# A change to a kernel

A Trainium2 kernel in Tile for eight cores. Each change is traced through the code before it is run; then its result is given, and at the end why.

## The inputs

From the reference program:

~~~python
D_MODEL = 1024
BATCH = 1
SEQ = 1024
DEPTH = 1
CHUNK = 64
D_MIX = D_MODEL
CONV_WIDTH = D_MIX // 2
CONV_GROUPS = 8
CONV_K = 3
HGRN_WIDTH = D_MIX - CONV_WIDTH
HGRN_HEADS = 4
HGRN_DK = HGRN_WIDTH // HGRN_HEADS
HGRN_DV = HGRN_WIDTH // HGRN_HEADS
N_PROJ_SLOTS = 7
PROJ_WIDTH = 3 * CONV_WIDTH + 4 * HGRN_WIDTH
MEM_LEN = 256
XATTN_HEADS = 4
XATTN_HEAD_DIM = D_MODEL // XATTN_HEADS
N_GROUPS = 4
EXPERTS_PER_GROUP = 4
N_EXPERTS = N_GROUPS * EXPERTS_PER_GROUP
TOPK_IN_GROUP = 2
D_EXPERT = D_MODEL // 2
EPS = 1e-6
kernel_name = "hymba_conv_hgrn2_xattn_hiermoe_block"
_drawn_inputs = setup_float32
def setup_float32(seed: int = 0) -> dict:
    key = jax.random.key(0)
    ks = jax.random.split(key, 24)
    f32 = jnp.float32
    def nrm(k, shape, scale):
        return jax.random.normal(k, shape, f32) * scale
    def gain(k, shape):
        return 1.0 + 0.02 * jax.random.normal(k, shape, f32)
    return {
        "x": jax.random.normal(ks[0], (BATCH, SEQ, D_MODEL), f32),
        "mem": jax.random.normal(ks[1], (BATCH, MEM_LEN, D_MODEL), f32),
        "mix_norm": gain(ks[2], (DEPTH, D_MODEL)),
        "w_in": nrm(ks[3], (DEPTH, D_MODEL, PROJ_WIDTH), D_MODEL ** -0.5),
        "conv_w": nrm(ks[4], (DEPTH, CONV_K, CONV_WIDTH), CONV_K ** -0.5),
        "hgrn_lb": jax.random.normal(ks[5], (DEPTH + 1, HGRN_WIDTH), f32),
        "hgrn_norm": gain(ks[6], (DEPTH, HGRN_WIDTH)),
        "w_out": nrm(ks[7], (DEPTH, D_MIX, D_MODEL), D_MIX ** -0.5),
        "xattn_norm": gain(ks[8], (DEPTH, D_MODEL)),
        "mem_norm": gain(ks[9], (DEPTH, D_MODEL)),
        "w_q": nrm(ks[10], (DEPTH, D_MODEL, D_MODEL), D_MODEL ** -0.5),
        "w_kv": nrm(ks[11], (DEPTH, D_MODEL, 2 * D_MODEL), D_MODEL ** -0.5),
        "w_o": nrm(ks[12], (DEPTH, D_MODEL, D_MODEL), D_MODEL ** -0.5),
        "ffn_norm": gain(ks[13], (DEPTH, D_MODEL)),
        "w_group": nrm(ks[14], (DEPTH, D_MODEL, N_GROUPS), D_MODEL ** -0.5),
        "b_group": nrm(ks[15], (DEPTH, N_GROUPS), 0.01),
        "w_expert": nrm(ks[16], (DEPTH, D_MODEL, N_EXPERTS), D_MODEL ** -0.5),
        "b_expert": nrm(ks[17], (DEPTH, N_EXPERTS), 0.01),
        "w_gate": nrm(ks[18], (DEPTH, N_EXPERTS, D_MODEL, D_EXPERT), D_MODEL ** -0.5),
        "w_up": nrm(ks[19], (DEPTH, N_EXPERTS, D_MODEL, D_EXPERT), D_MODEL ** -0.5),
        "w_down": nrm(ks[20], (DEPTH, N_EXPERTS, D_EXPERT, D_MODEL), D_EXPERT ** -0.5),
        "final_norm": gain(ks[21], (D_MODEL,)),
    }
def setup_float32(seed=0):
    import zlib
    import numpy as np
    out = dict(_drawn_inputs(seed))
    spreads = {}
    factors = {'hgrn_norm': 3.512,
     'xattn_norm': 7.599,
     'mem_norm': 8.0,
     'ffn_norm': 2.733,
     'b_group': 64.0,
     'b_expert': 24.082,
     'final_norm': 7.539}
    for name, (base, spread) in spreads.items():
        noise = np.random.default_rng([zlib.crc32(name.encode()), seed]).standard_normal(out[name].shape)
        drawn = base * np.exp(spread * noise) if base else spread * noise
        out[name] = __import__('jax').numpy.asarray(drawn.astype(out[name].dtype))
    for name, factor in factors.items():
        out[name] = (out[name] * factor).astype(out[name].dtype)
    return out
def setup_inputs():
    return {k: jnp.asarray(v).astype(jnp.bfloat16) for k, v in setup_float32(0).items()}
~~~

## The kernel

This version passes the check below. Parts that the changes do not touch are left out, as marked.

~~~python
import numpy as np
import concourse.bass as bass
from concourse import mybir
from concourse.replica_groups import get_cc_xor_peer_info
BF = mybir.dt.bfloat16
FH = mybir.dt.float16
F32 = mybir.dt.float32
ALU = mybir.AluOpType
ACT = mybir.ActivationFunctionType
AX = mybir.AxisListType
GROUP = [list(range(8))]
CORES = ("core_a", "core_b", "hbm")
EPS = 1e-6
CAP = 32
TAGS = {
    "t4": "memT0 memT1 h1T EA memin mf0 mf1 h1f hid sil og xs0 xs1 ys0 ys1 x1 x2",
    "t2": "ez uu ff lbt lb oml EDq EDk Xq Xk sg ccs cva wo wq wqT of lbr",
    "t1": "kk kT qT qs vv ks X1 X2 X3 qe ssend yb EL silr disp wdisp wtmp wdT hnr idf",
    "hx": "h1 h1l h2 h3 h3n cvt hidr mh00 mh01 mh10 mh11 gv vw h2T h3T pe pT yT",
    "xys": "lfh qw",
}
TAG_BUFS = {"t4": 8, "t2": 8, "t1": 10, "hx": 4, "xys": 1}
def input_shard_spec():
    return {
        "x": (None, CORES, None),
        "w_q": (None, "hbm", ("core_a", "core_b")),
        "w_o": (None, ("core_a", "core_b"), "hbm"),
        "w_gate": (None, CORES, None, None),
        "w_up": (None, CORES, None, None),
        "w_down": (None, CORES, None, None),
    }
# ... lines 32 to 48 left out
    mats.append(np.eye(128, dtype=np.float16))
# ... lines 50 to 53 left out
def _core_table():
    tab = np.zeros((8, 16), np.float32)
    for c in range(8):
        tab[c, :c] = 1.0
        if c:
            tab[c, 8 + c - 1] = 1.0
    return tab
def kernel(tc, ins, outs):
# ... lines 62 to 64 left out
    head = nc.snap(pid // 2) if hasattr(nc, "snap") else pid // 2
    consts = nc.inline_tensor(_decay_matrices(), "cmats")
    coretab = nc.inline_tensor(_core_table(), "coretab")
    E = mybir.EngineType
    with tc.tile_pool(name="sb", bufs=1) as sb, tc.tile_pool(name="wp", bufs=7) as wp, tc.tile_pool(
        name="ps", bufs=6, space=bass.MemoryType.PSUM
    ) as psp:
# ... lines 72 to 75 left out
        def T(shape, dt, name):
            if name in tags:
                return sb.tile(shape, dt, name=name, tag=tags[name], bufs=TAG_BUFS[tags[name]])
            return sb.tile(shape, dt, name=name)
        def PS(dt=F32):
            return psp.tile([128, 512 if dt == F32 else 1024], dt, name="ps", tag="ps", bufs=6)
        def RES(name):
            return psp.tile([128, 512], F32, name=name, tag="res", bufs=2)
        blall = T([128, 8, 4], F32, "blall")
        Sall = T([128, 8, 512], FH, "Sall")
        cnall = T([128, 8, 2], F32, "cnall")
        uall = T([128, 8, 8], FH, "uall")
        Gall = [T([128, 8, 512], FH, "Gall%d" % i) for i in range(2)]
        VWall = T([128, 8, 1024], FH, "VWall")
# ... lines 90 to 92 left out
        DEP = mybir.DependencyInfo(mybir.DependencyClass.Sync, mybir.DependencyReason.DATA)
        chain = []
        def big(dst, src, behind=None):
            d = nc.sync.dma_start(out=dst, in_=src)
            if behind is not None:
                tc.add_manual_dep(d.ins, behind.name, DEP, reason="leave the queues to the send")
            if len(chain) >= 3:
                tc.add_manual_dep(d.ins, chain[-3].ins.name, DEP, reason="pace the weight loads")
            chain.append(d)
            return d
        V = nc.vector
        A = nc.scalar
        P = nc.gpsimd
# ... lines 106 to 109 left out
        ) as cc:
            sb_, ss_, su_, sg0, sg1, sv_, sx0, sx1, sy0, sy1, sy2, sy3, *rest = cc.sems
            so_, sn_, sf_ = rest[0:4], rest[4], rest[5:]
            def last():
                t = cc.last_trigger
                return t.ins if hasattr(t, "ins") else t
            def bcast(dst, src, sem, pat="R p f -> S p R f", kind="repeat", after=None):
                cc.remote_dma_broadcast_einops(dst, src, remote_sem=sem, **{kind: pat})
                if after is not None:
                    tc.add_manual_dep(last(), after.ins.name, DEP, reason="send behind the weight loads")
                cc.wait_inc(sem, 16, acquire=[dst])
            A.preload_act_table_set("natural_log_exp_and_others")
            xin = T([128, 1024], BF, "xin")
            nc.sync.dma_start(out=xin[:], in_=ins["x"][0])
            rows = {}
            def row(i, n):
                s = ins[n][0:1, :] if len(ins[n].shape) == 2 else ins[n][:].unsqueeze(0)
                rows[i] = sb.tile([128, 1024], BF, name="row%d" % i, tag="row", bufs=3)
                nc.sync.dma_start(out=rows[i][:], in_=s.broadcast_to([128, 1024]))
            row(0, "mix_norm")
            cm = T([128, 8 * 128 + 32], FH, "cm")
            nc.sync.dma_start(out=cm[:], in_=consts[:, :])
            ident = cm[:, 896:1024]
            mask32 = cm[:, 1024:1056]
            win = ins["w_in"][0].rearrange("(k p) c -> p k c", p=128)
            W = {}
            def load_slot(nm, s):
                W[nm] = wp.tile([128, 8, 512], BF, name="w_" + nm, tag="wbig")
                for i in range(2):
                    big(W[nm][:, i * 4 : i * 4 + 4, :], win[:, i * 4 : i * 4 + 4, s * 512 : (s + 1) * 512])
            load_slot("hf", 4)
            lbr = T([128, 2, 512], BF, "lbr")
            for i in range(2):
                nc.sync.dma_start(out=lbr[:, i, :], in_=ins["hgrn_lb"][i : i + 1, :].broadcast_to([128, 512]))
            load_slot("hq", 3)
            load_slot("hi", 5)
            memin = T([128, 2, 1024], BF, "memin")
            big(memin[:], ins["mem"][0].rearrange("(a p) d -> p a d", p=128))
            row(1, "mem_norm")
            wkv = wp.tile([128, 2, 8, 256], BF, name="wkv", tag="wbig")
            kvsrc = ins["w_kv"][0].rearrange("(k p) c -> p k c", p=128)
            big(wkv[:, 0], kvsrc[:, :, bass.ds(head * 256, 256)])
            wq = T([128, 4, 256], BF, "wq")
            big(wq[:], ins["w_q"][0].rearrange("(k p) c -> p k c", p=128))
            load_slot("cc", 1)
            load_slot("cx", 2)
            load_slot("hg", 6)
            hnr = T([128, 512], BF, "hnr")
            nc.sync.dma_start(out=hnr[:], in_=ins["hgrn_norm"][0:1, :].broadcast_to([128, 512]))
            row(2, "xattn_norm")
            cwr = T([12, 128], BF, "cwr")
            nc.sync.dma_start(out=cwr[:], in_=ins["conv_w"][0].rearrange("j (a c) -> (j a) c", c=128))
            load_slot("cb", 0)
            big(wkv[:, 1], kvsrc[:, :, bass.ds(head * 256 + 1024, 256)])
            wo = T([128, 2, 512], BF, "wo")
            big(wo[:], ins["w_o"][0].rearrange("(k p) c -> p k c", p=128))
            wout = [wp.tile([128, 4, 1024], BF, name="wout%d" % i, tag="wbig") for i in range(2)]
            wosrc = ins["w_out"][0].rearrange("(k p) c -> p k c", p=128)
            for i in range(4):
                if i == 3:
# ... lines 170 to 174 left out
            V.memset(epsb[:, 0:1], EPS)
            V.memset(epsb[:, 1:2], 1.0)
            one = epsb[:, 1:2]
            Amat = T([128, 4, 128], FH, "Amat")
            V.memset(Amat[:], 0.0)
            zero = Amat[:].rearrange("p h t -> p (h t)")
            iot = T([128, CAP, 16], FH, "iot")
# ... lines 182 to 189 left out
            MM = nc.tensor.matmul
            def warm(p, n):
                for _ in range(n):
                    MM(p[:], lhsT=zero[:, 0:128], rhs=zero, start=True, stop=True)
            def rstd(src, nm):
                ss = T([128, 1], F32, "ss_" + nm)
                A.activation(junk[:], src, ACT.Square, accum_out=ss[:])
                rs = T([128, 1], F32, "rs_" + nm)
                A.activation(rs[:], ss[:], ACT.Ln, scale=1.0 / 1024, bias=epsb[:, 0:1])
                A.activation(rs[:], rs[:], ACT.Exp, scale=-0.5)
                return ss, rs
            def scaled(src, rs, gi, dst, hh):
                sl = slice(hh * 512, hh * 512 + 512)
                V.scalar_tensor_tensor(dst[:, sl], src[:, sl], rs[:], rows[gi][:, sl], ALU.mult, ALU.mult)
            def tposes(src, n, idn=None, dt=FH):
                pt = PS(dt)
                for k in range(n):
                    nc.tensor.transpose(pt[:, k * 128 : (k + 1) * 128], src(k), ident if idn is None else idn)
                return pt
            def v4(pt, a=0, b=4):
                return pt[:, a * 128 : b * 128].rearrange("p (a b) -> p a b", b=128)
            def evac8(pt, dst, n=8):
                half = n // 2
                A.activation(dst(0, half), v4(pt, 0, half), ACT.Copy)
                V.tensor_copy(dst(half, n), v4(pt, half, n))
            h1f = T([128, 1024], F32, "h1f")
            h1 = T([128, 1024], FH, "h1")
            h1l = T([128, 1024], FH, "h1l")
            h1T = T([128, 2, 8, 128], FH, "h1T")
            pw = PS()
            warm(pw, 9)
            ss1, rs1 = rstd(xin[:], "n1")
            for hh in range(2):
                sl = slice(hh * 512, hh * 512 + 512)
                scaled(xin, rs1, 0, h1f, hh)
                A.activation(h1[:, sl], h1f[:, sl], ACT.Copy)
            for hh in range(2):
                sl = slice(hh * 512, hh * 512 + 512)
# ... lines 228 to 237 left out
            lbt = T([128, 512], F32, "lbt")
            lb = T([128, 512], F32, "lb")
            oml = T([128, 512], F32, "oml")
            V.tensor_tensor(lbt[:], lbr[:, 1, :], lbr[:, 0, :], ALU.subtract)
            V.tensor_scalar(lbt[:], lbt[:], 43.0, None, ALU.min)
            A.activation(lbt[:], lbt[:], ACT.Exp)
            A.activation(lbt[:], lbt[:], ACT.Ln, bias=one)
            A.activation(lb[:], lbt[:], ACT.Exp, scale=-1.0)
            V.tensor_scalar(oml[:], lb[:], -1.0, 1.0, ALU.mult, ALU.add)
            V.tensor_scalar(irr[:, 1:2], irr[:, 0:1], 1.0 / 16, None, ALU.mult)
            def proj(nm, n=2, p=None):
                p = PS() if p is None else p
                for i in range(n):
                    for k in range(8):
                        MM(p[:], lhsT=h1T[:, i, k, :], rhs=W[nm][:, k, :],
                           start=(i == 0 and k == 0), stop=(i == n - 1 and k == 7))
                return p
            zf = proj("hf")
            zq = proj("hq")
            zv = proj("hi", 1)
            ez = T([128, 512], F32, "ez")
            uu = T([128, 512], F32, "uu")
            ff = T([128, 512], F32, "ff")
            V.tensor_scalar(ez[:], zf[:], -43.0, None, ALU.max)
            A.activation(ez[:], ez[:], ACT.Exp, scale=-1.0)
            A.activation(ez[:], ez[:], ACT.Ln, bias=one)
            A.activation(ez[:], ez[:], ACT.Exp, scale=-1.0)
            qs = T([128, 512], FH, "qs")
            V.tensor_copy(qs[:], zq[:])
            V.tensor_tensor(uu[:], oml[:], ez[:], ALU.mult)
            V.tensor_tensor(ff[:], uu[:], lb[:], ALU.add)
            kk = T([128, 512], FH, "kk")
            P.tensor_tensor(kk[:], oml[:], uu[:], ALU.subtract)
            A.activation(ff[:], ff[:], ACT.Ln)
            rsm = [rstd(memin[:, 0, :], "m0")[1]]
            lfh = T([128, 2, 512], FH, "lfh")
            V.tensor_copy(lfh[:, 0, :], ff[:])
            V.tensor_tensor(lfh[:, 1, :], ff[:], lfh[:, 0, :], ALU.subtract)
            vv = T([128, 512], FH, "vv")
            A.activation(vv[:], zv[:], ACT.Copy)
            memT = [T([128, 8, 256], FH, "memT0")]
            mf, mh = [], []
            def mem_scale(a):
                mf.append(T([128, 1024], F32, "mf%d" % a))
                mh.append([T([128, 1024], FH, "mh%d0" % a)])
                for hh in range(2):
                    sl = slice(hh * 512, hh * 512 + 512)
                    scaled(memin[:, a, :], rsm[a], 1, mf[a], hh)
                    A.activation(mh[a][0][:, sl], mf[a][:, sl], ACT.Copy)
            def mem_tpose(a, lo):
                pt = tposes(lambda k: mh[a][lo][:, k * 128 : (k + 1) * 128], 8)
                V.tensor_copy(memT[lo][:, :, a * 128 : a * 128 + 128], v4(pt, 0, 8))
            EA = T([128, 4, 512], FH, "EA")
            blast = T([128, 4], F32, "blast")
            def decay(h):
                pa = PS()
                for i in range(2):
                    MM(pa[:], lhsT=lfh[:, i, h * 128 : h * 128 + 128], rhs=cm[:, 0:512],
                       start=(i == 0), stop=(i == 1))
                V.tensor_copy(blast[:, h : h + 1], pa[:, 511:512])
                A.activation(EA[:, h, :], pa[:], ACT.Exp)
            def projT(nm, p=None):
                p = PS() if p is None else p
                for a in range(4):
                    for k in range(8):
                        MM(p[:, a * 128 : a * 128 + 128], lhsT=W[nm][:, k, a * 128 : a * 128 + 128],
                           rhs=h1T[:, 0, k, :], start=(k == 0), stop=(k == 7))
                return p
            pl = PS()
            for i in range(2):
                MM(pl[:], lhsT=cm[:, 640:768], rhs=lfh[:, i, :], start=(i == 0), stop=(i == 1))
            EL = T([128, 512], FH, "EL")
            A.activation(EL[:], pl[:], ACT.Exp)
            mem_scale(0)
            ks = T([128, 512], FH, "ks")
            V.tensor_tensor(ks[:], kk[:], EL[:], ALU.mult)
            rsm.append(rstd(memin[:, 1, :], "m1")[1])
            ptq = tposes(lambda k: qs[:, k * 128 : (k + 1) * 128], 4)
            ptk = tposes(lambda k: kk[:, k * 128 : (k + 1) * 128], 4)
            qT = T([128, 4, 128], FH, "qT")
            V.tensor_copy(qT[:], v4(ptq))
            kT = T([128, 4, 128], FH, "kT")
            V.tensor_copy(kT[:], v4(ptk))
            pst = PS()
            for h in range(4):
                MM(pst[:, h * 128 : h * 128 + 128], lhsT=ks[:, h * 128 : h * 128 + 128],
                   rhs=vv[:, h * 128 : h * 128 + 128], start=True, stop=True)
            ssend = T([128, 512], FH, "ssend")
            V.tensor_copy(ssend[:], pst[:])
            bcast(Sall[:], ssend[:], ss_)
            mem_tpose(0, 0)
            for h in range(4):
                decay(h)
            bcast(blall[:], blast[:], sb_)
            mem_scale(1)
            pd = PS()
            for h in range(4):
                for i in range(2):
                    MM(pd[:, h * 128 : h * 128 + 128], lhsT=lfh[:, i, h * 128 : h * 128 + 128],
                       rhs=cm[:, 512:640], start=(i == 0), stop=(i == 1))
            EDq = T([128, 512], F32, "EDq")
            EDk = T([128, 512], F32, "EDk")
            A.activation(EDq[:], pd[:], ACT.Exp)
            A.activation(EDk[:], pd[:], ACT.Exp, scale=-1.0)
            wqT = T([128, 2, 4, 128], BF, "wqT")
            ptw = PS(BF)
            for et in range(2):
                for dtile in range(4):
                    i = et * 4 + dtile
                    nc.tensor.transpose(ptw[:, i * 128 : i * 128 + 128], wq[:, dtile, et * 128 : et * 128 + 128], ident_bf[:])
            A.activation(wqT[:].rearrange("p a b c -> p (a b c)"), ptw[:], ACT.Copy)
            mem_tpose(1, 0)
            pcc = projT("cc")
            ccs = T([128, 512], F32, "ccs")
            A.activation(ccs[:], pcc[:], ACT.Copy)
            kvT = T([128, 2, 2, 256], FH, "kvT")
            def kvproj(i):
                p = PS()
                nlo = 1
                for et in range(2):
                    for lo in range(nlo):
                        for k in range(8):
                            MM(p[:, et * 256 : et * 256 + 256], lhsT=wkv[:, i, k, et * 128 : et * 128 + 128],
                               rhs=memT[lo][:, k, :], start=(lo == 0 and k == 0), stop=(lo == nlo - 1 and k == 7))
                hi = kvT[:, i].rearrange("p a b -> p (a b)")
                A.activation(hi, p[:], ACT.Copy)
            X = [T([128, 4, 128], FH, "X%d" % (i + 1)) for i in range(3)]
            for lv, blk in enumerate((128, 64, 32)):
                hb = blk // 2
# ... lines 367 to 386 left out
            A.activation(wj[:], wj[:], ACT.Exp)
            P.tensor_tensor(wj[:], wj[:], mskb, ALU.mult)
            P.tensor_copy(wjh[:], wj[:, 0:5, :])
            kvproj(0)
            p1 = PS()
            for h in range(4):
                MM(p1[0:64, h * 64 : h * 64 + 64], lhsT=X[0][:, h, 0:64], rhs=X[0][:, h, 64:128],
# ... lines 394 to 415 left out
                    Amat[o : o + 32, :, o : o + 32],
                    p3[o : o + 32, 0:128].rearrange("p (h t) -> p h t", h=4),
                    mask32[o : o + 32, :].unsqueeze(1).to_broadcast([32, 4, 32]), ALU.mult)
            pcx = projT("cx")
            uT = T([128, 4, 130], F32, "uT")
            P.memset(uT[:, :, 0:2], 0.0)
            V.tensor_tensor(uT[:, :, 2:130], ccs[:].rearrange("p (a t) -> p a t", a=4),
                            pcx[:].rearrange("p (a t) -> p a t", a=4), ALU.mult)
            uh = T([128, 8], FH, "uh")
            V.tensor_copy(uh[:].rearrange("p (a t) -> p a t", a=4), uT[:, :, 128:130])
            bcast(uall[:], uh[:], su_)
            pcw = PS(BF)
            nc.tensor.transpose(pcw[:, 0:12], cwr[:], ident_bf[0:12, 0:12])
            cw = T([128, 12], F32, "cw")
            V.tensor_copy(cw[:], pcw[:, 0:12])
            cva = T([128, 4, 128], F32, "cva")
            cvt = T([128, 4, 128], F32, "cvt")
            P.tensor_tensor(cva[:], uT[:, :, 0:128], cw[:, 0:4].unsqueeze(2).to_broadcast([128, 4, 128]), ALU.mult)
            for j in (1, 2):
                P.tensor_tensor(cvt[:], uT[:, :, j : j + 128],
                                cw[:, 4 * j : 4 * j + 4].unsqueeze(2).to_broadcast([128, 4, 128]), ALU.mult)
                P.tensor_tensor(cva[:], cva[:], cvt[:], ALU.add)
            qw = T([128, 7, 4, 128], FH, "qw")
            for j in range(5):
                V.tensor_tensor(qw[:, j], qe[:], wjh[:, j, :].unsqueeze(2).to_broadcast([128, 4, 128]), ALU.mult)
# ... lines 441 to 455 left out
                    A.activation(gv[:, g * 512 : g * 512 + 512], p[:], ACT.Copy)
            for g in range(2):
                bcast(Gall[g][:], gv[:, g * 512 : g * 512 + 512], (sg0, sg1)[g], after=wlast if g == 0 else None)
            zg = proj("hg", 1, RES("zg"))
            sg = T([128, 512], F32, "sg")
            V.tensor_scalar(sg[:], zg[:], -43.0, None, ALU.max)
            A.activation(sg[:], sg[:], ACT.Exp, scale=-1.0)
# ... lines 463 to 494 left out
            for h in range(4):
                hs = slice(h * 128, h * 128 + 128)
                V.scalar_tensor_tensor(yb[:, hs], po[:, hs], ors[:, h : h + 1], sg[:, hs], ALU.mult, ALU.mult)
            kvproj(1)
            vw = T([128, 1024], FH, "vw")
            for mt in range(2):
                p = PS()
                for et in range(2):
                    MM(p[:], lhsT=kvT[:, 1, et, mt * 128 : mt * 128 + 128], rhs=wo[:, et, :],
                       start=(et == 0), stop=(et == 1))
                if mt:
                    V.tensor_copy(vw[:, mt * 512 : mt * 512 + 512], p[:])
                else:
                    A.activation(vw[:, mt * 512 : mt * 512 + 512], p[:], ACT.Copy)
            bcast(VWall[:], vw[:], sv_)
            vtrig = last()
            row(3, "ffn_norm")
            bias = T([128, 20], BF, "bias")
            nc.sync.dma_start(out=bias[:, 0:4], in_=ins["b_group"][0:1, :].broadcast_to([128, 4]))
# ... lines 514 to 519 left out
            def load_expert(e, which, behind=None):
                for t, n, p in ((wg, "w_gate", 8), (wu, "w_up", 8), (wd, "w_down", 4)):
                    if n not in which:
                        continue
                    t.append(wp.tile([128, p, 4096 // p], BF, name="%s%d" % (n, e), tag="wbig"))
                    s = ins[n][0, e].rearrange("(k p) f -> p k f", p=128)
                    for i in range(2):
                        sl = slice(i * p // 2, (i + 1) * p // 2)
                        big(t[e][:, sl], s[:, sl], behind)
                        behind = None
            load_expert(0, ("w_gate", "w_up", "w_down"), vtrig)
            load_expert(1, ("w_gate",))
            xr2 = [RES("xres%d" % n) for n in range(2)]
            for n in range(2):
                MM(xr2[n][:], lhsT=ident_bf[:], rhs=xin[:, n * 512 : n * 512 + 512], start=True, stop=False)
                for k in range(4):
                    MM(xr2[n][:], lhsT=yT[:, k, :], rhs=wout[0][:, k, n * 512 : n * 512 + 512], start=False, stop=False)
            pty = tposes(lambda k: yb[:, k * 128 : (k + 1) * 128], 4)
            evac8(pty, lambda a, b: yT[:, 4 + a : 4 + b, :], n=4)
            for n in range(2):
                for k in range(4):
                    MM(xr2[n][:], lhsT=yT[:, 4 + k, :], rhs=wout[1][:, k, n * 512 : n * 512 + 512], start=False, stop=(k == 3))
            def square(tiles, n):
                A.activation(junk[:, n * 512 : n * 512 + 512], xr2[n][:], ACT.Square, accum_out=tiles[0][:, n : n + 1])
            def stats(tiles, order):
                ss, b0, rs = tiles
                a, b = order
                V.tensor_scalar(b0[:], ss[:, a : a + 1], 1.0 / 1024, EPS, ALU.mult, ALU.add)
                A.activation(rs[:], ss[:, b : b + 1], ACT.Ln, scale=1.0 / 1024, bias=b0[:, 0:1])
                A.activation(rs[:], rs[:], ACT.Exp, scale=-0.5)
                return rs
            def keep(nm):
                t = T([128, 1024], F32, nm)
                for n in range(2):
                    A.activation(t[:, n * 512 : n * 512 + 512], xr2[n][:], ACT.Copy)
                return t
            def restart(t):
                for n in range(2):
                    MM(xr2[n][:], lhsT=idf[:], rhs=t[:, n * 512 : n * 512 + 512], start=True, stop=False)
            def normed(gi, dst, dstT, nm, dummies):
                for n in range(2):
                    sl = slice(n * 512, n * 512 + 512)
                    V.scalar_tensor_tensor(dst[:, sl], xr2[n][:], rr[:], rows[gi][:, sl], ALU.mult, ALU.mult)
                warm(*dummies)
                tiles = T([128, 2], F32, "ss_" + nm), T([128, 1], F32, "b0_" + nm), T([128, 1], F32, "rs_" + nm)
                pts = [tposes(lambda k: dst[:, (4 * n + k) * 128 : (4 * n + k + 1) * 128], 4) for n in range(2)]
                square(tiles, 0)
                A.activation(dstT[:, 0:4, :], v4(pts[0]), ACT.Copy)
                square(tiles, 1)
                rs = stats(tiles, (0, 1))
                V.tensor_copy(dstT[:, 4:8, :], v4(pts[1]))
                return rs
            h2 = T([128, 1024], FH, "h2")
            ps_s = [PS() for g in range(2)]
            h2T = T([128, 8, 128], FH, "h2T")
            rs2 = normed(2, h2, h2T, "n2", (ps_s[0], 4))
            x1 = keep("x1")
            sc = T([128, 1], F32, "sc")
            nsc = T([128, 1], F32, "nsc")
# ... lines 579 to 604 left out
            for g in range(2):
                pt = tposes(lambda k: pe[:, 2 * g + k // 2, (k % 2) * 128 : (k % 2) * 128 + 128], 4)
                evac8(pt, lambda a, b: pT[:, 4 * g + a : 4 * g + b, :], n=4)
            for g in range(2):
                for f in range(2):
                    for hm in range(4):
                        MM(xr2[f][:], lhsT=pT[:, 4 * g + hm, :],
                           rhs=VWv[:, 2 * g + hm // 2, f, (hm % 2) * 512 : (hm % 2) * 512 + 512],
                           start=False, stop=(g == 1 and hm == 3))
            h3 = T([128, 1024], FH, "h3")
            pw3 = PS()
            h3T = T([128, 8, 128], FH, "h3T")
            rs3 = normed(3, h3, h3T, "n3", (pw3, 3))
            x2 = keep("x2")
            rs3n = T([128, 1], F32, "rs3n")
            V.tensor_tensor(rs3n[:], rs3[:], irr[:, 0:1], ALU.mult)
# ... lines 621 to 705 left out
                    def gu(dst, wt, f, k):
                        MM(dst.rearrange("p (h r c) -> p h r c", h=2, r=8), lhsT=wt[e][:, k, f * 128 : f * 128 + 128],
                           rhs=xr[k // 4][:, :, k % 4, e, :].rearrange("p r (h c) -> p h r c", h=2), start=(k == 0), stop=(k == 7))
# ... lines 709 to 805 left out
            def rounds(r):
                extra_round(r)
                if (r + 1) * CAP < 128:
                    with tc.If(nmax > (r + 1) * CAP):
                        rounds(r + 1)
            og = T([128, 1024], F32, "og")
            of = T([128, 1024], BF, "of")
            def combine(e):
                ysrc = lambda i, n: yrecv[2 + n][:, 0] if i == 3 else yrecv[i // 2][:, i % 2, n * 512 : n * 512 + 512]
                for i in (2 * e, 2 * e + 1):
                    for n in range(2):
                        MM(xr2[n][:], lhsT=wdT[:, i, :], rhs=ysrc(i, n),
                           start=False, stop=(i == 3))
            st4 = [T([128, 2], F32, "ss_n4"), T([128, 1], F32, "b0_n4"), T([128, 1], F32, "rs_n4")]
            def finish():
                combine(1)
                for n in range(2):
                    sl = slice(n * 512, n * 512 + 512)
                    V.tensor_tensor(og[:, sl], xr2[n][:], rows[4][:, sl], ALU.mult)
                for n in (1, 0):
                    square(st4, n)
                rs4 = stats(st4, (1, 0))
                for n in range(4):
                    sl = slice(n * 256, n * 256 + 256)
# ... lines 830 to 856 left out
~~~

## The check

Each version is built for the chip and then run in the instruction-level simulator with its race detector on. The run must end, and the outputs must be finite and agree with the reference within bounds. A version can fail by a data race, a semaphore race, a deadlock, NaN or inf, wrong values, a read of memory that it has not written, or a refusal by the build. The simulator fills memory that was never written with NaN and refuses most reads of bytes that still belong to an earlier tile. Tile gives a tile its slot at its first write; tiles of one tag take their slots in the order in which the code first writes them, while other ready work may be reordered; a deadlock over slots is found when the kernel is built. The race detector takes semaphore waits and drains, with what follows from them, as order. Queue order serves between TensorE's matmuls and transposes, except in the row-tile case below; on another engine it does not order a compute instruction's write after an earlier compute instruction's read, whatever the distance. It also counts as data races, when nothing orders them, two engines on one PSUM bank and 32-partition quadrant, reads included; two matmuls from different row tiles of one tiling mode into one bank and quadrant; and two Pool instructions in which different Q7 cores both read or both write the same 16 partitions, the cores being counted from each operand's start partition. A wait on an engine's compute instruction covers its earlier compute instructions. Most reads of SBUF or PSUM bytes last written under another tensor's name are refused, padding included.

## Change 1, to the kernel above

~~~diff
--- before.py
+++ after.py
@@ -118,7 +118,6 @@
                 if after is not None:
                     tc.add_manual_dep(last(), after.ins.name, DEP, reason="send behind the weight loads")
                 cc.wait_inc(sem, 16, acquire=[dst])
-            A.preload_act_table_set("natural_log_exp_and_others")
             xin = T([128, 1024], BF, "xin")
             nc.sync.dma_start(out=xin[:], in_=ins["x"][0])
             rows = {}
@@ -126,7 +125,10 @@
                 s = ins[n][0:1, :] if len(ins[n].shape) == 2 else ins[n][:].unsqueeze(0)
                 rows[i] = sb.tile([128, 1024], BF, name="row%d" % i, tag="row", bufs=3)
                 nc.sync.dma_start(out=rows[i][:], in_=s.broadcast_to([128, 1024]))
-            row(0, "mix_norm")
+            flat = T([1, 5, 1024], BF, "flat")
+            for i, (n, w) in enumerate((("mix_norm", 1024), ("hgrn_lb", 1024), ("mem_norm", 1024), ("xattn_norm", 1024), ("hgrn_norm", 512))):
+                src = ins[n].rearrange("a b -> (a b)").unsqueeze(0) if n == "hgrn_lb" else ins[n][0:1, :]
+                A.dma_start(out=flat[:, i, 0:w], in_=src)
             cm = T([128, 8 * 128 + 32], FH, "cm")
             nc.sync.dma_start(out=cm[:], in_=consts[:, :])
             ident = cm[:, 896:1024]
@@ -138,31 +140,24 @@
                 for i in range(2):
                     big(W[nm][:, i * 4 : i * 4 + 4, :], win[:, i * 4 : i * 4 + 4, s * 512 : (s + 1) * 512])
             load_slot("hf", 4)
-            lbr = T([128, 2, 512], BF, "lbr")
-            for i in range(2):
-                nc.sync.dma_start(out=lbr[:, i, :], in_=ins["hgrn_lb"][i : i + 1, :].broadcast_to([128, 512]))
             load_slot("hq", 3)
             load_slot("hi", 5)
+            load_slot("cc", 1)
+            load_slot("cx", 2)
             memin = T([128, 2, 1024], BF, "memin")
             big(memin[:], ins["mem"][0].rearrange("(a p) d -> p a d", p=128))
-            row(1, "mem_norm")
+            cwr = T([12, 128], BF, "cwr")
+            nc.sync.dma_start(out=cwr[:], in_=ins["conv_w"][0].rearrange("j (a c) -> (j a) c", c=128))
             wkv = wp.tile([128, 2, 8, 256], BF, name="wkv", tag="wbig")
             kvsrc = ins["w_kv"][0].rearrange("(k p) c -> p k c", p=128)
             big(wkv[:, 0], kvsrc[:, :, bass.ds(head * 256, 256)])
+            big(wkv[:, 1], kvsrc[:, :, bass.ds(head * 256 + 1024, 256)])
             wq = T([128, 4, 256], BF, "wq")
             big(wq[:], ins["w_q"][0].rearrange("(k p) c -> p k c", p=128))
-            load_slot("cc", 1)
-            load_slot("cx", 2)
-            load_slot("hg", 6)
-            hnr = T([128, 512], BF, "hnr")
-            nc.sync.dma_start(out=hnr[:], in_=ins["hgrn_norm"][0:1, :].broadcast_to([128, 512]))
-            row(2, "xattn_norm")
-            cwr = T([12, 128], BF, "cwr")
-            nc.sync.dma_start(out=cwr[:], in_=ins["conv_w"][0].rearrange("j (a c) -> (j a) c", c=128))
-            load_slot("cb", 0)
-            big(wkv[:, 1], kvsrc[:, :, bass.ds(head * 256 + 1024, 256)])
             wo = T([128, 2, 512], BF, "wo")
             big(wo[:], ins["w_o"][0].rearrange("(k p) c -> p k c", p=128))
+            load_slot("hg", 6)
+            load_slot("cb", 0)
             wout = [wp.tile([128, 4, 1024], BF, name="wout%d" % i, tag="wbig") for i in range(2)]
             wosrc = ins["w_out"][0].rearrange("(k p) c -> p k c", p=128)
             for i in range(4):
@@ -175,6 +170,9 @@
             V.memset(epsb[:, 0:1], EPS)
             V.memset(epsb[:, 1:2], 1.0)
             one = epsb[:, 1:2]
+            pm1 = T([1, 2, 128], BF, "pm1")
+            V.memset(pm1[:, 0, :], 1.0)
+            V.memset(pm1[:, 1, :], -1.0)
             Amat = T([128, 4, 128], FH, "Amat")
             V.memset(Amat[:], 0.0)
             zero = Amat[:].rearrange("p h t -> p (h t)")
@@ -191,6 +189,9 @@
             def warm(p, n):
                 for _ in range(n):
                     MM(p[:], lhsT=zero[:, 0:128], rhs=zero, start=True, stop=True)
+            def spread(p, i, o=0, sign=0, start=True, stop=True):
+                MM(p[:], lhsT=pm1[:, sign, :], rhs=flat[:, i, o : o + 512], start=start, stop=stop)
+                return p
             def rstd(src, nm):
                 ss = T([128, 1], F32, "ss_" + nm)
                 A.activation(junk[:], src, ACT.Square, accum_out=ss[:])
@@ -200,7 +201,8 @@
                 return ss, rs
             def scaled(src, rs, gi, dst, hh):
                 sl = slice(hh * 512, hh * 512 + 512)
-                V.scalar_tensor_tensor(dst[:, sl], src[:, sl], rs[:], rows[gi][:, sl], ALU.mult, ALU.mult)
+                g = gi[hh][:] if isinstance(gi, list) else rows[gi][:, sl]
+                V.scalar_tensor_tensor(dst[:, sl], src[:, sl], rs[:], g, ALU.mult, ALU.mult)
             def tposes(src, n, idn=None, dt=FH):
                 pt = PS(dt)
                 for k in range(n):
@@ -217,11 +219,21 @@
             h1l = T([128, 1024], FH, "h1l")
             h1T = T([128, 2, 8, 128], FH, "h1T")
             pw = PS()
-            warm(pw, 9)
+            warm(pw, 5)
+            g0 = [spread(RES("g0"), 0, hh * 512) for hh in range(2)]
+            plb = PS()
+            spread(plb, 1, 512, 0, True, False)
+            spread(plb, 1, 0, 1, False, True)
+            for i, w in ((2, 2), (3, 2), (4, 1)):
+                rows[i - 1] = T([128, w * 512], BF, "row%d" % (i - 1))
+                for hh in range(w):
+                    P.tensor_copy(rows[i - 1][:, hh * 512 : hh * 512 + 512], spread(PS(), i, hh * 512)[:])
+            hnr = rows.pop(3)
+            A.preload_act_table_set("natural_log_exp_and_others")
             ss1, rs1 = rstd(xin[:], "n1")
             for hh in range(2):
                 sl = slice(hh * 512, hh * 512 + 512)
-                scaled(xin, rs1, 0, h1f, hh)
+                scaled(xin, rs1, g0, h1f, hh)
                 A.activation(h1[:, sl], h1f[:, sl], ACT.Copy)
             for hh in range(2):
                 sl = slice(hh * 512, hh * 512 + 512)
@@ -238,8 +250,7 @@
             lbt = T([128, 512], F32, "lbt")
             lb = T([128, 512], F32, "lb")
             oml = T([128, 512], F32, "oml")
-            V.tensor_tensor(lbt[:], lbr[:, 1, :], lbr[:, 0, :], ALU.subtract)
-            V.tensor_scalar(lbt[:], lbt[:], 43.0, None, ALU.min)
+            V.tensor_scalar(lbt[:], plb[:], 43.0, None, ALU.min)
             A.activation(lbt[:], lbt[:], ACT.Exp)
             A.activation(lbt[:], lbt[:], ACT.Ln, bias=one)
             A.activation(lb[:], lbt[:], ACT.Exp, scale=-1.0)
@@ -251,6 +262,13 @@
                     for k in range(8):
                         MM(p[:], lhsT=h1T[:, i, k, :], rhs=W[nm][:, k, :],
                            start=(i == 0 and k == 0), stop=(i == n - 1 and k == 7))
+                return p
+            def projT(nm, p=None):
+                p = PS() if p is None else p
+                for a in range(4):
+                    for k in range(8):
+                        MM(p[:, a * 128 : a * 128 + 128], lhsT=W[nm][:, k, a * 128 : a * 128 + 128],
+                           rhs=h1T[:, 0, k, :], start=(k == 0), stop=(k == 7))
                 return p
             zf = proj("hf")
             zq = proj("hq")
@@ -269,10 +287,10 @@
             kk = T([128, 512], FH, "kk")
             P.tensor_tensor(kk[:], oml[:], uu[:], ALU.subtract)
             A.activation(ff[:], ff[:], ACT.Ln)
-            rsm = [rstd(memin[:, 0, :], "m0")[1]]
             lfh = T([128, 2, 512], FH, "lfh")
             V.tensor_copy(lfh[:, 0, :], ff[:])
             V.tensor_tensor(lfh[:, 1, :], ff[:], lfh[:, 0, :], ALU.subtract)
+            pcc = projT("cc")
             vv = T([128, 512], FH, "vv")
             A.activation(vv[:], zv[:], ACT.Copy)
             memT = [T([128, 8, 256], FH, "memT0")]
@@ -296,28 +314,33 @@
                        start=(i == 0), stop=(i == 1))
                 V.tensor_copy(blast[:, h : h + 1], pa[:, 511:512])
                 A.activation(EA[:, h, :], pa[:], ACT.Exp)
-            def projT(nm, p=None):
-                p = PS() if p is None else p
-                for a in range(4):
-                    for k in range(8):
-                        MM(p[:, a * 128 : a * 128 + 128], lhsT=W[nm][:, k, a * 128 : a * 128 + 128],
-                           rhs=h1T[:, 0, k, :], start=(k == 0), stop=(k == 7))
-                return p
+            for h in range(4):
+                decay(h)
+            bcast(blall[:], blast[:], sb_)
             pl = PS()
             for i in range(2):
                 MM(pl[:], lhsT=cm[:, 640:768], rhs=lfh[:, i, :], start=(i == 0), stop=(i == 1))
             EL = T([128, 512], FH, "EL")
             A.activation(EL[:], pl[:], ACT.Exp)
-            mem_scale(0)
-            ks = T([128, 512], FH, "ks")
-            V.tensor_tensor(ks[:], kk[:], EL[:], ALU.mult)
-            rsm.append(rstd(memin[:, 1, :], "m1")[1])
             ptq = tposes(lambda k: qs[:, k * 128 : (k + 1) * 128], 4)
             ptk = tposes(lambda k: kk[:, k * 128 : (k + 1) * 128], 4)
             qT = T([128, 4, 128], FH, "qT")
             V.tensor_copy(qT[:], v4(ptq))
             kT = T([128, 4, 128], FH, "kT")
             V.tensor_copy(kT[:], v4(ptk))
+            ks = T([128, 512], FH, "ks")
+            V.tensor_tensor(ks[:], kk[:], EL[:], ALU.mult)
+            pd = PS()
+            for h in range(4):
+                for i in range(2):
+                    MM(pd[:, h * 128 : h * 128 + 128], lhsT=lfh[:, i, h * 128 : h * 128 + 128],
+                       rhs=cm[:, 512:640], start=(i == 0), stop=(i == 1))
+            ccs = T([128, 512], F32, "ccs")
+            A.activation(ccs[:], pcc[:], ACT.Copy)
+            EDq = T([128, 512], F32, "EDq")
+            EDk = T([128, 512], F32, "EDk")
+            A.activation(EDq[:], pd[:], ACT.Exp)
+            A.activation(EDk[:], pd[:], ACT.Exp, scale=-1.0)
             pst = PS()
             for h in range(4):
                 MM(pst[:, h * 128 : h * 128 + 128], lhsT=ks[:, h * 128 : h * 128 + 128],
@@ -325,42 +348,20 @@
             ssend = T([128, 512], FH, "ssend")
             V.tensor_copy(ssend[:], pst[:])
             bcast(Sall[:], ssend[:], ss_)
-            mem_tpose(0, 0)
-            for h in range(4):
-                decay(h)
-            bcast(blall[:], blast[:], sb_)
-            mem_scale(1)
-            pd = PS()
-            for h in range(4):
-                for i in range(2):
-                    MM(pd[:, h * 128 : h * 128 + 128], lhsT=lfh[:, i, h * 128 : h * 128 + 128],
-                       rhs=cm[:, 512:640], start=(i == 0), stop=(i == 1))
-            EDq = T([128, 512], F32, "EDq")
-            EDk = T([128, 512], F32, "EDk")
-            A.activation(EDq[:], pd[:], ACT.Exp)
-            A.activation(EDk[:], pd[:], ACT.Exp, scale=-1.0)
-            wqT = T([128, 2, 4, 128], BF, "wqT")
-            ptw = PS(BF)
-            for et in range(2):
-                for dtile in range(4):
-                    i = et * 4 + dtile
-                    nc.tensor.transpose(ptw[:, i * 128 : i * 128 + 128], wq[:, dtile, et * 128 : et * 128 + 128], ident_bf[:])
-            A.activation(wqT[:].rearrange("p a b c -> p (a b c)"), ptw[:], ACT.Copy)
-            mem_tpose(1, 0)
-            pcc = projT("cc")
-            ccs = T([128, 512], F32, "ccs")
-            A.activation(ccs[:], pcc[:], ACT.Copy)
-            kvT = T([128, 2, 2, 256], FH, "kvT")
-            def kvproj(i):
-                p = PS()
-                nlo = 1
-                for et in range(2):
-                    for lo in range(nlo):
-                        for k in range(8):
-                            MM(p[:, et * 256 : et * 256 + 256], lhsT=wkv[:, i, k, et * 128 : et * 128 + 128],
-                               rhs=memT[lo][:, k, :], start=(lo == 0 and k == 0), stop=(lo == nlo - 1 and k == 7))
-                hi = kvT[:, i].rearrange("p a b -> p (a b)")
-                A.activation(hi, p[:], ACT.Copy)
+            pcx = projT("cx")
+            uT = T([128, 4, 130], F32, "uT")
+            P.memset(uT[:, :, 0:2], 0.0)
+            V.tensor_tensor(uT[:, :, 2:130], ccs[:].rearrange("p (a t) -> p a t", a=4),
+                            pcx[:].rearrange("p (a t) -> p a t", a=4), ALU.mult)
+            uh = T([128, 8], FH, "uh")
+            V.tensor_copy(uh[:].rearrange("p (a t) -> p a t", a=4), uT[:, :, 128:130])
+            bcast(uall[:], uh[:], su_)
+            pcw = PS(BF)
+            nc.tensor.transpose(pcw[:, 0:12], cwr[:], ident_bf[0:12, 0:12])
+            cw = T([128, 12], F32, "cw")
+            V.tensor_copy(cw[:], pcw[:, 0:12])
+            rsm = [rstd(memin[:, a, :], "m%d" % a)[1] for a in range(2)]
+            mem_scale(0)
             X = [T([128, 4, 128], FH, "X%d" % (i + 1)) for i in range(3)]
             for lv, blk in enumerate((128, 64, 32)):
                 hb = blk // 2
@@ -387,7 +388,22 @@
             A.activation(wj[:], wj[:], ACT.Exp)
             P.tensor_tensor(wj[:], wj[:], mskb, ALU.mult)
             P.tensor_copy(wjh[:], wj[:, 0:5, :])
-            kvproj(0)
+            cva = T([128, 4, 128], F32, "cva")
+            cvt = T([128, 4, 128], F32, "cvt")
+            P.tensor_tensor(cva[:], uT[:, :, 0:128], cw[:, 0:4].unsqueeze(2).to_broadcast([128, 4, 128]), ALU.mult)
+            for j in (1, 2):
+                P.tensor_tensor(cvt[:], uT[:, :, j : j + 128],
+                                cw[:, 4 * j : 4 * j + 4].unsqueeze(2).to_broadcast([128, 4, 128]), ALU.mult)
+                P.tensor_tensor(cva[:], cva[:], cvt[:], ALU.add)
+            mem_tpose(0, 0)
+            mem_scale(1)
+            wqT = T([128, 2, 4, 128], BF, "wqT")
+            ptw = PS(BF)
+            for et in range(2):
+                for dtile in range(4):
+                    i = et * 4 + dtile
+                    nc.tensor.transpose(ptw[:, i * 128 : i * 128 + 128], wq[:, dtile, et * 128 : et * 128 + 128], ident_bf[:])
+            A.activation(wqT[:].rearrange("p a b c -> p (a b c)"), ptw[:], ACT.Copy)
             p1 = PS()
             for h in range(4):
                 MM(p1[0:64, h * 64 : h * 64 + 64], lhsT=X[0][:, h, 0:64], rhs=X[0][:, h, 64:128],
@@ -416,25 +432,20 @@
                     Amat[o : o + 32, :, o : o + 32],
                     p3[o : o + 32, 0:128].rearrange("p (h t) -> p h t", h=4),
                     mask32[o : o + 32, :].unsqueeze(1).to_broadcast([32, 4, 32]), ALU.mult)
-            pcx = projT("cx")
-            uT = T([128, 4, 130], F32, "uT")
-            P.memset(uT[:, :, 0:2], 0.0)
-            V.tensor_tensor(uT[:, :, 2:130], ccs[:].rearrange("p (a t) -> p a t", a=4),
-                            pcx[:].rearrange("p (a t) -> p a t", a=4), ALU.mult)
-            uh = T([128, 8], FH, "uh")
-            V.tensor_copy(uh[:].rearrange("p (a t) -> p a t", a=4), uT[:, :, 128:130])
-            bcast(uall[:], uh[:], su_)
-            pcw = PS(BF)
-            nc.tensor.transpose(pcw[:, 0:12], cwr[:], ident_bf[0:12, 0:12])
-            cw = T([128, 12], F32, "cw")
-            V.tensor_copy(cw[:], pcw[:, 0:12])
-            cva = T([128, 4, 128], F32, "cva")
-            cvt = T([128, 4, 128], F32, "cvt")
-            P.tensor_tensor(cva[:], uT[:, :, 0:128], cw[:, 0:4].unsqueeze(2).to_broadcast([128, 4, 128]), ALU.mult)
-            for j in (1, 2):
-                P.tensor_tensor(cvt[:], uT[:, :, j : j + 128],
-                                cw[:, 4 * j : 4 * j + 4].unsqueeze(2).to_broadcast([128, 4, 128]), ALU.mult)
-                P.tensor_tensor(cva[:], cva[:], cvt[:], ALU.add)
+            mem_tpose(1, 0)
+            kvT = T([128, 2, 2, 256], FH, "kvT")
+            def kvproj(i):
+                p = PS()
+                nlo = 1
+                for et in range(2):
+                    for lo in range(nlo):
+                        for k in range(8):
+                            MM(p[:, et * 256 : et * 256 + 256], lhsT=wkv[:, i, k, et * 128 : et * 128 + 128],
+                               rhs=memT[lo][:, k, :], start=(lo == 0 and k == 0), stop=(lo == nlo - 1 and k == 7))
+                hi = kvT[:, i].rearrange("p a b -> p (a b)")
+                A.activation(hi, p[:], ACT.Copy)
+            kvproj(0)
+            kvproj(1)
             qw = T([128, 7, 4, 128], FH, "qw")
             for j in range(5):
                 V.tensor_tensor(qw[:, j], qe[:], wjh[:, j, :].unsqueeze(2).to_broadcast([128, 4, 128]), ALU.mult)
@@ -456,6 +467,18 @@
                     A.activation(gv[:, g * 512 : g * 512 + 512], p[:], ACT.Copy)
             for g in range(2):
                 bcast(Gall[g][:], gv[:, g * 512 : g * 512 + 512], (sg0, sg1)[g], after=wlast if g == 0 else None)
+            vw = T([128, 1024], FH, "vw")
+            for mt in range(2):
+                p = PS()
+                for et in range(2):
+                    MM(p[:], lhsT=kvT[:, 1, et, mt * 128 : mt * 128 + 128], rhs=wo[:, et, :],
+                       start=(et == 0), stop=(et == 1))
+                if mt:
+                    V.tensor_copy(vw[:, mt * 512 : mt * 512 + 512], p[:])
+                else:
+                    A.activation(vw[:, mt * 512 : mt * 512 + 512], p[:], ACT.Copy)
+            bcast(VWall[:], vw[:], sv_)
+            vtrig = last()
             zg = proj("hg", 1, RES("zg"))
             sg = T([128, 512], F32, "sg")
             V.tensor_scalar(sg[:], zg[:], -43.0, None, ALU.max)
@@ -495,19 +518,6 @@
             for h in range(4):
                 hs = slice(h * 128, h * 128 + 128)
                 V.scalar_tensor_tensor(yb[:, hs], po[:, hs], ors[:, h : h + 1], sg[:, hs], ALU.mult, ALU.mult)
-            kvproj(1)
-            vw = T([128, 1024], FH, "vw")
-            for mt in range(2):
-                p = PS()
-                for et in range(2):
-                    MM(p[:], lhsT=kvT[:, 1, et, mt * 128 : mt * 128 + 128], rhs=wo[:, et, :],
-                       start=(et == 0), stop=(et == 1))
-                if mt:
-                    V.tensor_copy(vw[:, mt * 512 : mt * 512 + 512], p[:])
-                else:
-                    A.activation(vw[:, mt * 512 : mt * 512 + 512], p[:], ACT.Copy)
-            bcast(VWall[:], vw[:], sv_)
-            vtrig = last()
             row(3, "ffn_norm")
             bias = T([128, 20], BF, "bias")
             nc.sync.dma_start(out=bias[:, 0:4], in_=ins["b_group"][0:1, :].broadcast_to([128, 4]))
@@ -532,10 +542,11 @@
             xr2 = [RES("xres%d" % n) for n in range(2)]
             for n in range(2):
                 MM(xr2[n][:], lhsT=ident_bf[:], rhs=xin[:, n * 512 : n * 512 + 512], start=True, stop=False)
+            pty = tposes(lambda k: yb[:, k * 128 : (k + 1) * 128], 4)
+            evac8(pty, lambda a, b: yT[:, 4 + a : 4 + b, :], n=4)
+            for n in range(2):
                 for k in range(4):
                     MM(xr2[n][:], lhsT=yT[:, k, :], rhs=wout[0][:, k, n * 512 : n * 512 + 512], start=False, stop=False)
-            pty = tposes(lambda k: yb[:, k * 128 : (k + 1) * 128], 4)
-            evac8(pty, lambda a, b: yT[:, 4 + a : 4 + b, :], n=4)
             for n in range(2):
                 for k in range(4):
                     MM(xr2[n][:], lhsT=yT[:, 4 + k, :], rhs=wout[1][:, k, n * 512 : n * 512 + 512], start=False, stop=(k == 3))
@@ -560,9 +571,12 @@
                 for n in range(2):
                     sl = slice(n * 512, n * 512 + 512)
                     V.scalar_tensor_tensor(dst[:, sl], xr2[n][:], rr[:], rows[gi][:, sl], ALU.mult, ALU.mult)
-                warm(*dummies)
                 tiles = T([128, 2], F32, "ss_" + nm), T([128, 1], F32, "b0_" + nm), T([128, 1], F32, "rs_" + nm)
-                pts = [tposes(lambda k: dst[:, (4 * n + k) * 128 : (4 * n + k + 1) * 128], 4) for n in range(2)]
+                pts = []
+                for n in range(2):
+                    pts.append(tposes(lambda k: dst[:, (4 * n + k) * 128 : (4 * n + k + 1) * 128], 4))
+                    if n == 0:
+                        warm(*dummies)
                 square(tiles, 0)
                 A.activation(dstT[:, 0:4, :], v4(pts[0]), ACT.Copy)
                 square(tiles, 1)
@@ -572,7 +586,7 @@
             h2 = T([128, 1024], FH, "h2")
             ps_s = [PS() for g in range(2)]
             h2T = T([128, 8, 128], FH, "h2T")
-            rs2 = normed(2, h2, h2T, "n2", (ps_s[0], 4))
+            rs2 = normed(2, h2, h2T, "n2", (ps_s[0], 2))
             x1 = keep("x1")
             sc = T([128, 1], F32, "sc")
             nsc = T([128, 1], F32, "nsc")
@@ -605,8 +619,8 @@
             for g in range(2):
                 pt = tposes(lambda k: pe[:, 2 * g + k // 2, (k % 2) * 128 : (k % 2) * 128 + 128], 4)
                 evac8(pt, lambda a, b: pT[:, 4 * g + a : 4 * g + b, :], n=4)
-            for g in range(2):
-                for f in range(2):
+            for f in range(2):
+                for g in range(2):
                     for hm in range(4):
                         MM(xr2[f][:], lhsT=pT[:, 4 * g + hm, :],
                            rhs=VWv[:, 2 * g + hm // 2, f, (hm % 2) * 512 : (hm % 2) * 512 + 512],
@@ -614,7 +628,7 @@
             h3 = T([128, 1024], FH, "h3")
             pw3 = PS()
             h3T = T([128, 8, 128], FH, "h3T")
-            rs3 = normed(3, h3, h3T, "n3", (pw3, 3))
+            rs3 = normed(3, h3, h3T, "n3", (pw3, 2))
             x2 = keep("x2")
             rs3n = T([128, 1], F32, "rs3n")
             V.tensor_tensor(rs3n[:], rs3[:], irr[:, 0:1], ALU.mult)
@@ -822,8 +836,7 @@
                 for n in range(2):
                     sl = slice(n * 512, n * 512 + 512)
                     V.tensor_tensor(og[:, sl], xr2[n][:], rows[4][:, sl], ALU.mult)
-                for n in (1, 0):
-                    square(st4, n)
+                    square(st4, 1 - n)
                 rs4 = stats(st4, (1, 0))
                 for n in range(4):
                     sl = slice(n * 256, n * 256 + 256)
~~~

### Trace

1. The hunks, in the diff's order.
   - `A.preload_act_table_set` leaves the head and returns after the spreads, before `rstd(xin[:], "n1")`.
   - `row(0, ...)` becomes `flat = T([1, 5, 1024], BF, "flat")` with five loads on the scalar queue.
   - `lbr`, `row(1)`, `row(2)` and the `hnr` loads go; the `wbig` loads are reordered.
   - `pm1` `[1, 2, 128]` BF is new, with two VectorE memsets; `spread` is a new K=1 matmul.
   - `scaled` takes a list as gain.
   - `warm(pw, 5)`; `g0` uses two `res` tiles, `plb` one `ps` tile, and five further `PS()` tiles are copied by `P.tensor_copy` into `rows[1]`, `rows[2]`, `rows[3]`; `hnr = rows.pop(3)`.
   - `lbt` is taken from `plb`.
   - `projT`, `decay`, `pd`, `pcx`, conv, `mem_*`, `kvproj` and `vw` move earlier; the sends of `sb_`, `ss_`, `su_`, `sv_` move with them.
   - `wout[0]` matmuls follow `pty`; `warm(*dummies)` falls between two transpose groups; the `f`/`g` loops swap; `square(st4, 1 - n)` joins the `og` loop.

2. The flat loads. `hgrn_lb` is `[2, 512]`, since DEPTH + 1 = 2; the rearrange gives 1024 elements, then `[1, 1024]`, matching `flat[:, 1, 0:1024]`. `hgrn_norm` is `[1, 512]` and fills `flat[:, 4, 0:512]`. The index order is 0 mix, 1 lb, 2 mem, 3 xattn, 4 hgrn. Is any unwritten half of slot 4 read? The loop entry `(4, 1)` gives `w = 1`, so only `o = 0`, columns 0..511, is read, and the NaN half stays untouched.

3. The operands of `spread`. `lhsT=pm1[:, sign, :]` is `[1, 128]` bf16, `rhs=flat[:, i, o : o + 512]` is `[1, 512]` bf16, and the output is `[128, 512]` F32, which is 2048 bytes, one bank. The contraction has length one, so each partition receives a copy of the row, exact because the factor is 1.0 or -1.0. Both operands start at partition 0. For `plb`, the first matmul (`o=512`, sign 0, start) writes lb[1], and the second (`o=0`, sign 1, no start) adds -lb[0]. That is lb[1] - lb[0], the old subtraction. The `first_mm` group is opened and closed in one bank, with nothing else in it.

4. The bank count. `ps` holds 6 and `res` 2, together 8 banks. By first writes, `pw` takes ps slot 1, `plb` slot 2, and the five spread tiles slots 3, 4, 5, 6, then 1 again. Slot 1 is free once the five `warm` matmuls end; `pw` has no reader. No cycle arises here: `plb` is released by the `tensor_scalar` into `lbt`, and the `ps` tiles needed ahead of it, `pt0` and `pt1`, can take slots that the spread copies free. The `g0` tiles take both `res` slots and are freed by `scaled(xin, rs1, g0, h1f, hh)`, well before `zg`.

5. The readers of those five tiles. The line is
   `P.tensor_copy(rows[i - 1][:, hh * 512 : hh * 512 + 512], spread(PS(), i, hh * 512)[:])`.
   `P = nc.gpsimd`, and `spread` returns `p`, the tile from `PS()`, which is allocated by `psp.tile`, with `space=bass.MemoryType.PSUM`. First trip: i = 2, hh = 0, source a PSUM bank, destination `rows[1][:, 0:512]`. Middle trip: i = 3, hh = 0, into `rows[2][:, 0:512]`. Last trip: i = 4, hh = 0, into `rows[3][:, 0:512]`. All five have a PSUM source on the Pool engine. Is that legal? The Trainium skill's page "PSUM — Partial Sum Buffer" states that GpSimd can neither read nor write PSUM, and that an operation of that engine with a PSUM operand fails the back end's verifier. Could the tool move it to another engine? The call names `nc.gpsimd` rather than `nc.any`, so the engine is fixed. Nothing conditional surrounds the loop; the instruction exists in every build.

6. A cross-check with the other Pool lines. `kk` comes from `oml` and `uu`, both `T` tiles in SBUF; `wj`, `cva`, `cvt` and `uT` are SBUF as well, `cw` is first copied from `pcw` by `V.tensor_copy`. The moved conv lines therefore stay legal, and the five copies of step 5 are the only Pool reads of PSUM in the printed diff.

7. The remaining new PSUM readers. `scaled` reads `g0[hh][:]` as its only PSUM tensor, with `xin` in SBUF and `rs[:]` a pointer scalar, so VectorE's limit of one PSUM tensor input holds. `V.tensor_scalar(lbt[:], plb[:], ...)` has one tensor input. Both are on an engine that reads PSUM.

8. The row tiles. `rows[i - 1] = T([128, w * 512], BF, "row%d" % (i - 1))` makes `rows[1]`, `rows[2]` of 1024 columns and `rows[3]` of 512; `rows.pop(3)` hands the last to `hnr`, and `row(3, "ffn_norm")` later refills key 3 from the `row` tag. Consumers find the same values at indices 1 and 2.

9. The moved sends. `vv` precedes `pst`; `ks` follows `EL`; `decay` needs only `lfh` and `cm`, both written above. `mem_scale(0)` needs `rsm`, now formed for both halves directly before it, and `mem_tpose(1, 0)` precedes `kvproj(0)` and `kvproj(1)`. `wkv[:, 1]` is loaded next to `wkv[:, 0]`. `vw` reads `kvT[:, 1]`, written by `kvproj(1)`, and `vtrig` is still bound before `load_expert(0, ..., vtrig)`.

10. The `wbig` order with 7 buffers: hf, hq, hi, cc, cx, wkv, hg fill seven; `cb` and `wout` then need releases of hf, hq and hi, whose readers `zf`, `zq`, `zv` come first and depend on none of the later loads. No slot cycle follows from the printed lines.

11. The late hunks. `wout[0]` matmuls accumulate after the identity matmul with `start=True` per bank and before `stop=(k == 3)`. In the swapped loops the last trip for each f is g = 1, hm = 3, so `stop` still ends each group. In `finish`, n = 0 squares bank 1 and n = 1 squares bank 0; `stats(st4, (1, 0))` reads both afterwards. Part of `finish` is left out, and nothing here rests on it.

12. Weighing. The values, slots and send order close on quoted lines. The five `P.tensor_copy` calls with a PSUM source do not: the engine has no path to that memory, and they are met while the kernel is built, before any simulated instruction. The forecast is a refusal by the build, certain on every schedule.

Verdict before the run: the build refuses it (chance of passing: 3 in 100).

### Result

The version was refused by the build.

~~~text
ValueError: I-231 (InstTensorCopy): ins[0], tensor 'ps_229', is in PSUM, which the Pool engine (nc.gpsimd) cannot read or write, and the compiler refuses it. Issue this instruction on nc.vector or nc.scalar, or give it a tensor in SBUF
~~~

## Trying a fix

Step 5 found this fault. The message's `ins[0]`, tensor `ps_229`, is the `spread(PS(), i, hh * 512)[:]` source of a `P.tensor_copy`. The repair needs an engine that reads PSUM at that single line, which issues all five copies; VectorE also leaves the later activation-table preload ahead of ScalarE's activations.

~~~diff
--- before.py
+++ after.py
@@ -228,5 +228,5 @@
                 rows[i - 1] = T([128, w * 512], BF, "row%d" % (i - 1))
                 for hh in range(w):
-                    P.tensor_copy(rows[i - 1][:, hh * 512 : hh * 512 + 512], spread(PS(), i, hh * 512)[:])
+                    V.tensor_copy(rows[i - 1][:, hh * 512 : hh * 512 + 512], spread(PS(), i, hh * 512)[:])
             hnr = rows.pop(3)
             A.preload_act_table_set("natural_log_exp_and_others")
~~~

VectorE may read one F32 PSUM tensor and write bf16 to SBUF, so the five copies become legal and their values stay exact. Each reader depends only on its own matmul, so the six `ps` slots still turn over. The remaining risk is a fault hidden by the refusal: `flat`, the three row tiles and `pm1` add about 15.5 KiB per partition, and the sends are reordered around left-out lines. Chance of passing: 77 in 100.

The patched version was refused by the build.

~~~text
ValueError: Not enough space for pool "wp" with 56 kb per partition, max_allocated=0 in MemoryType.SB. There was 40.5 kb per partition left
Pool allocated at kernel.py:69
~~~

### A second try, on top of the first

The run confirms the first cause: the Pool refusal is gone and a space fault that it hid now shows. The message gives pool `wp` 56 kb per partition, which is 7 buffers of 8 kb for `wbig`, with 40.5 kb left: 15.5 kb short. The change adds exactly that to pool `sb` in slots of their own: `flat` 10 kb although it has one partition, `row1` and `row2` 2 kb each, `row3` 1 kb, `pm1` 0.5 kb. Removing `lbr` and the old `hnr` frees nothing, since tags `t2` and `t1` keep their 8 and 10 buffers, and tag `row` keeps 3. A repair can put the new tiles into existing slots. Five separate flat rows fit the 2 kb slots of `t2`, `pm1` and `hnr` fit `t1`, and the two gain rows fit `row`; cutting `wbig` would endanger its load order.

~~~diff
--- before.py
+++ after.py
@@ -126,8 +126,9 @@
                 rows[i] = sb.tile([128, 1024], BF, name="row%d" % i, tag="row", bufs=3)
                 nc.sync.dma_start(out=rows[i][:], in_=s.broadcast_to([128, 1024]))
-            flat = T([1, 5, 1024], BF, "flat")
+            flat = []
             for i, (n, w) in enumerate((("mix_norm", 1024), ("hgrn_lb", 1024), ("mem_norm", 1024), ("xattn_norm", 1024), ("hgrn_norm", 512))):
                 src = ins[n].rearrange("a b -> (a b)").unsqueeze(0) if n == "hgrn_lb" else ins[n][0:1, :]
-                A.dma_start(out=flat[:, i, 0:w], in_=src)
+                flat.append(sb.tile([1, w], BF, name="flat%d" % i, tag="t2", bufs=TAG_BUFS["t2"]))
+                A.dma_start(out=flat[i][:], in_=src)
             cm = T([128, 8 * 128 + 32], FH, "cm")
             nc.sync.dma_start(out=cm[:], in_=consts[:, :])
@@ -171,5 +172,5 @@
             V.memset(epsb[:, 1:2], 1.0)
             one = epsb[:, 1:2]
-            pm1 = T([1, 2, 128], BF, "pm1")
+            pm1 = sb.tile([1, 2, 128], BF, name="pm1", tag="t1", bufs=TAG_BUFS["t1"])
             V.memset(pm1[:, 0, :], 1.0)
             V.memset(pm1[:, 1, :], -1.0)
@@ -191,5 +192,5 @@
                     MM(p[:], lhsT=zero[:, 0:128], rhs=zero, start=True, stop=True)
             def spread(p, i, o=0, sign=0, start=True, stop=True):
-                MM(p[:], lhsT=pm1[:, sign, :], rhs=flat[:, i, o : o + 512], start=start, stop=stop)
+                MM(p[:], lhsT=pm1[:, sign, :], rhs=flat[i][:, o : o + 512], start=start, stop=stop)
                 return p
             def rstd(src, nm):
@@ -226,5 +227,8 @@
             spread(plb, 1, 0, 1, False, True)
             for i, w in ((2, 2), (3, 2), (4, 1)):
-                rows[i - 1] = T([128, w * 512], BF, "row%d" % (i - 1))
+                if i == 4:
+                    rows[i - 1] = T([128, 512], BF, "hnr")
+                else:
+                    rows[i - 1] = sb.tile([128, 1024], BF, name="row%d" % (i - 1), tag="row", bufs=3)
                 for hh in range(w):
                     V.tensor_copy(rows[i - 1][:, hh * 512 : hh * 512 + 512], spread(PS(), i, hh * 512)[:])
~~~

The added 15.5 kb returns to zero, so `wp` should fit as before. In `t2`, five flat rows, `wq`, `wo` and `lbt` fill eight slots, and `lb` waits for a spread that depends on none of the later tiles. In `t1`, `pm1` is free after the spreads; `row` serves rows 1, 2 and 3 at once. A slot cycle or race through left-out lines in the reordered code remains possible. Chance of passing: 72 in 100.

The patched version passed the check.

The patch cures both faults. VectorE may read PSUM, and the new tiles now fit in slots that exist. The pass bears out the values and send order of the patched version in the simulator, not on a chip. It gives up `flat` as one tile, and `lb` now waits for a slot of `t2`. The second patch puts `hnr` in `t1`, likely through left-out lines that build `tags` from `TAGS`.

## Why change 1 failed

Two rules decide the case. By the skill's PSUM page GpSimd cannot read or write PSUM, and the build refuses such an instruction. Before the change a DMA with `broadcast_to` put the gain rows directly into SBUF, so Pool had no part in them.

The refusal hid a second fault. An SBUF pool reserves its slots per partition, and a tile with a tag of its own adds its full row length times its buffers (one in `sb`), even when it spans one partition. Tiles of one tag share that tag's buffers. Before the change `rows` used tag `row`, while `lbr` and `hnr` used `t2` and `t1`, so these loads added no slots beyond the tags. The change gave `flat`, `pm1` and the three row tiles slots of their own and left the shared tags at their size, so the pool opened after `sb` no longer fitted.

On a chip. The build refuses this version, so no program exists and nothing reaches a chip.

The trace in hindsight. Step 5 decided the first refusal, rightly. Step 1 is false in part, without effect on the verdict: it says that `mem_*` and `kvproj` move earlier, but in the diff `mem_scale`, `mem_tpose` and `kvproj(0)` move later, and only `kvproj(1)` moves earlier. The send on `ss_`, which it lists among the moved ones, is an unmoved line of the diff; `decay` and the send on `sb_`, which came after it, now come before it. Step 6 partly rests on left-out lines: it calls `wj` SBUF, but its allocation is not printed. SBUF space was never summed in the trace: step 8 lists the row tiles without their slots, and step 12 lets the slots close, which the second run contradicts for SBUF space. The patched version then passed with the reordered code of steps 9 to 11.

To carry over. When a change fills an SBUF row from a matmul result, check that the engine of the evacuating copy can read PSUM; a copy written on `nc.gpsimd` is refused at build. Then sum the SBUF bytes that a change adds per partition: each new tag takes its largest tile times its buffers, one-partition tiles included, and a shared tag grows where a new tile exceeds its slot size.
